# A change to a kernel

A Trainium2 kernel in raw Bass for eight cores. Each change is traced through the code before it is run; then its result is given, and at the end why.

## The inputs

From the reference program:

~~~python
D_MODEL = 1024
BATCH = 1
SEQ = 1024
DEPTH = 2
N_MIXERS = 4
HEAD_DIM = 64
N_HEADS = D_MODEL // HEAD_DIM
D_FF = 4 * D_MODEL
Q_BLOCK = 128
ROPE_THETA = 500000.0
ROT_DIM = HEAD_DIM // 4
RMS_EPS = 1e-6
NEG_INF = -1e30
FORCE_SCORE = 1e9
POOL_WINDOWS = (2, 4, 8, 16)
POOL_GROUP = D_MODEL // len(POOL_WINDOWS)
CONV_WIDTH = 3
NSA_KV_HEADS = 4
NSA_GROUP = N_HEADS // NSA_KV_HEADS
CMP_BLOCK = 32
CMP_STRIDE = 16
SLC_BLOCK = 64
SLC_TOPK = 16
WIN = 512
CMP_HIDDEN = 256
kernel_name = "hybrid_fox_pool_conv_nsa_trunk"
~~~

The reference program's inputs, by name, type and shape, before any split over the cores:

~~~text
x: float32 [1, 1024, 1024]
positions: int32 [1024]
l0_norm_mix: float32 [1024]
l0_fox_w_qkv: float32 [1024, 3072]
l0_fox_w_f: float32 [1024, 16]
l0_fox_b_f: float32 [16]
l0_fox_w_o: float32 [1024, 1024]
l0_norm_mlp: float32 [1024]
l0_mlp_w1: float32 [1024, 4096]
l0_mlp_w2: float32 [4096, 1024]
l1_norm_mix: float32 [1024]
l1_pool_w: float32 [4, 256, 256]
l1_pool_scale: float32 [1024]
l1_norm_mlp: float32 [1024]
l1_mlp_w1: float32 [1024, 4096]
l1_mlp_w2: float32 [4096, 1024]
l2_norm_mix: float32 [1024]
l2_conv_w_in: float32 [1024, 3072]
l2_conv_w: float32 [3, 1024]
l2_conv_w_out: float32 [1024, 1024]
l2_norm_mlp: float32 [1024]
l2_mlp_w1: float32 [1024, 4096]
l2_mlp_w2: float32 [4096, 1024]
l3_norm_mix: float32 [1024]
l3_nsa_w_in: float32 [1024, 2608]
l3_nsa_cmp_pe_k: float32 [32, 64]
l3_nsa_cmp_w1_k: float32 [2048, 256]
l3_nsa_cmp_w2_k: float32 [256, 64]
l3_nsa_cmp_pe_v: float32 [32, 64]
l3_nsa_cmp_w1_v: float32 [2048, 256]
l3_nsa_cmp_w2_v: float32 [256, 64]
l3_nsa_w_o: float32 [1024, 1024]
l3_norm_mlp: float32 [1024]
l3_mlp_w1: float32 [1024, 4096]
l3_mlp_w2: float32 [4096, 1024]
final_norm: float32 [1024]
~~~

## The kernel

This version passes the check below. Parts that the changes do not touch are left out, as marked.

~~~python
from contextlib import ExitStack
import numpy as np
import concourse.bass as bass
from concourse import mybir
F32 = mybir.dt.float32
F32R = mybir.dt.float32r
ACT = mybir.ActivationFunctionType
ALU = mybir.AluOpType
CORES = 8
T = 1024
D = 1024
P = 128
KD = D // P
HEADS = 16
HD = 64
PAIRS = HEADS // 2
FF = 4096
NF = FF // P
WINDOWS = (2, 4, 8, 16)
HALO = max(WINDOWS)
OWN = T // CORES
QN = OWN + HALO
Q2 = 2 * QN
# ... lines 24 to 31 stand in the diff
SCALE = HD ** -0.5
EPS = 1e-6
# ... lines 34 to 40 stand in the diff
STAT_AT = 14
O_EARLY = 2
O_AHEAD = 5
O_LAST = 4
GROUP = HALF // P
STACK = (slice(0, HALO), slice(32, 32 + HALO), slice(64, 64 + HALO))
# ... lines 47 to 55 left out
FIRST_LIMIT = 8
FIRST_AHEAD = 2
UP1_AHEAD = 15
TAIL_AHEAD = 8
def unit_order():
# ... lines 61 to 69 stand in the diff
        order += [("dn0", j, part) for part in range(NF // KD)]
        if j == POOL_AT:
            order.append(("pool", 0))
    order.append(("pool", 1))
    order += [("up1", c, kk) for kk in range(KPAIRS) for c in range(FIRST_GROUPS)]
    for c in range(FIRST_GROUPS, GROUPS):
        order += [("up1", c, kk) for kk in range(KPAIRS)]
        if c > FIRST_GROUPS:
            order += [("dn1", (c - FIRST_GROUPS - 1) * GROUP + i) for i in range(GROUP)]
    order += [("dn1", f) for f in range((GROUPS - FIRST_GROUPS - 1) * GROUP, NF)]
    return order
UNITS = unit_order()
U = {name: n for n, name in enumerate(UNITS)}
FIRST_B = U["o", 0]
UP1_ORDER = [name for name in UNITS if name[0] == "up1"]
def build(nc, weights, w_vg, x_t, x_own, b_f, gains, pool_scale, key_cols, mask, tri_in, ident_in, band_in, band_halo_in,
          gain_out, out):
    ctx = ExitStack()
    with ctx:
        def sem(name):
            return ctx.enter_context(nc.semaphore(name))
        base = (nc.sbuf_base + 31) // 32 * 32
        ctx.enter_context(nc.sbuf_tensor("arena", [P, ARENA // 4], F32))
        def at(name, shape, dt, off):
            return nc.alloc_sbuf_tensor_at(name, shape, dt, offset=base + off)
# ... lines 95 to 107 left out
        xr = at("residual", [P, KD * QN], F32, 7 * KB)
        sq_r = at("residual_squares", [P, KD * QN], F32, 7 * KB + 4608)
        GT = NT * HEADS
        tri, gate_z, gate_l, gate_a, gate_e = (at(n, [P, GT], F32, 7 * KB + 512 * i) for i, n in enumerate(
            ("lower_triangle", "gate_z", "gate_l", "gate_a", "gate_earlier")))
        keys_sb = at("key_cols", [P, 2 * NT], F32, 7 * KB + 2560)
        bf_sb = at("b_f", [P, HEADS], F32, 7 * KB + 2624)
# ... lines 115 to 121 stand in the diff
        RA = 112 * KB
        LP = 144 * KB
        x_stage = [at(f"x_stage{k}", [P, T], F32, LP + 4 * KB * k) for k in range(KD)]
        vg_raw = at("w_vg_raw", [P, KD * VG], F32, RA)
# ... lines 126 to 132 stand in the diff
        q_sb = [at(f"queries{i}", [P, QN], F32, HT + 576 * i) for i in range(2)]
        SC = HT + 4608
        sum_tmp = at("sum_tmp", [P, NT * Q2 // 2], F32, SC)
        max_all = at("max_all", [P, Q2], F32, SC + 4608)
        rstd_row = at("rstd_row", [P, QN], F32, SC + 5760)
# ... lines 138 to 141 left out
        idle_in = at("idle_operand", [P, HALF], F32, SC + 1024)
# ... lines 143 to 154 left out
        y_nat = at("y_nat", [P, D], F32, HT + 4 * KB)
        S2 = 198 * KB
# ... lines 157 to 159 left out
        z_stack = [at(f"pool_z_halo_parts{g}", [STACKED, 2 * P], F32R, off) for g, off in enumerate(
            (S2 + 1152, S2 + 3200, S2 + 6400, 1536))]
        y_sq = at("y_squares", [P, HALF], F32, S2)
        st_row = at("rstd_own_row", [P, QN], F32, S2 + 5760)
        st_ms = at("own_mean_square", [P, QN], F32, 1536)
# ... lines 165 to 180 stand in the diff
        ident_s, mask_s, gains_s, bf_s, tri_s = (sem(n) for n in ("ident_in", "mask_in", "gains_in", "bf_in", "tri_in"))
        keys_s, pscale_s, band_s, band_halo_s, xr_s, gout_s = (sem(n) for n in (
            "keys_in", "pscale_in", "band_in", "band_halo_in", "residual_in", "gain_row_in"))
# ... lines 184 to 189 stand in the diff
        consts_ready, e_zeroed, masked = sem("consts_ready"), sem("e_zeroed"), sem("masked")
        xg_hi, xg_lo, sq_done, sq_added = sem("xg_hi"), sem("xg_lo"), sem("sq_done"), sem("sq_added")
        stat_full, ms_done, rt_done, newton, rstd_done = (sem(n) for n in ("stat_full", "ms_done", "rt_done", "newton",
                                                                            "rstd_done"))
        diag_done, row_full, row_done = sem("diag_done"), sem("row_full"), sem("row_done")
        gate_step, gate_act = sem("gate_step"), sem("gate_act")
        col_full, ncol_done = sem("col_full"), sem("ncol_done")
        proj_full = sem("proj_full")
        v_done = sem("v_done")
        scale_done, k_done = sem("scale_done"), sem("k_done")
        q_half_done, q_step = sem("q_half_done"), sem("q_step")
        s_full, s_used, idle_ready = sem("s_full"), sem("s_used"), sem("idle_ready")
        max_step, max_done, sub_done, exp_done = sem("max_step"), sem("max_done"), sem("sub_done"), sem("exp_done")
        sum_step, sum_full, inv_done = sem("sum_step"), sem("sum_full"), sem("inv_done")
        pv_full, o_done, o_hi_done, o_lo_done = sem("pv_full"), sem("o_done"), sem("o_hi_done"), sem("o_lo_done")
        o_full, dn0_full, z_full = sem("o_full"), sem("dn0_full"), sem("z_full")
        x1_step, x2_step, x3_done = sem("x1_step"), sem("x2_step"), sem("x3_done")
        h_hi, h_lo, g_hi, g_lo, m_hi, m_lo = (sem(n) for n in ("h_hi", "h_lo", "g_hi", "g_lo", "m_hi", "m_lo"))
        sq1_step, sq2_done, sq2_added, sq3_done = (sem(n) for n in ("sq1_step", "sq2_done", "sq2_added", "sq3_done"))
        o_stat, dn0_stat, pool_stat = sem("o_stat"), sem("dn0_stat"), sem("pool_stat")
        inv1_step, inv3_step = sem("inv1_step"), sem("inv3_step")
        up_full, up_half, up_sum, up_relu, up_sq, hid_hi, hid_lo = (sem(n) for n in (
            "up_full", "up_half", "up_sum", "up_relu", "up_sq", "hid_hi", "hid_lo"))
        stacks_zeroed = sem("stacks_zeroed")
        z_hi_done, z_lo_done, z_twice_done, band_hi_done, band_lo_done, pooled = (sem(n) for n in (
            "z_hi_done", "z_lo_done", "z_twice_done", "band_hi_done", "band_lo_done", "pooled"))
        nat_full, nat_done = sem("nat_full"), sem("nat_done")
        relu1, sq1, turned, hid1_hi, hid1_lo = (sem(n) for n in ("relu1", "relu1_squared", "turned", "hid1_hi", "hid1_lo"))
        dn_full, y_sum, ss_done, fin_step, fin_rt = (sem(n) for n in ("dn_full", "y_sum", "ss_done", "fin_step", "fin_rt"))
        y_gain, y_done = sem("y_gain"), [sem(f"y_done{i}") for i in range(2)]
        y_out = [sem(f"y_out{i}") for i in range(2)]
        block = ctx.enter_context(nc.Block())
# ... lines 222 to 234 stand in the diff
                proj_banks.append(K1_BANK)
            elif name[0] == "v":
                proj_banks.append(LATER_V_BANKS[name[2]])
            else:
                proj_banks.append(9 - next(b for b in reversed(proj_banks) if b in (4, 5)))
        def proj_bank(n):
            return proj_banks[n]
        PV_BANKS, SUM_BANKS = [6] * (PAIRS - 1) + [4], [6] * (PAIRS - 1) + [5]
        def score_psum(t, half):
            return bank(t // 2 % 2 * 2 + half)[:, t % 2 * QN:(t % 2 + 1) * QN]
# ... lines 245 to 253 left out
        SS = VG + 16
        def xr_cols(j, first=0):
# ... lines 256 to 261 left out
        def used(u):
            name = UNITS[u]
            what = name[0]
            if what in "vkq":
                last = {"v": ("v", name[1], NT - 1), "k": ("k", name[1], 1), "q": name}[what]
                return proj_full, PROJ[last] + 1
            if what == "o":
                return o_full, name[1] + 1
            if what == "up0":
                return up_full, name[1] // 2 + 1
            if what == "dn0":
                parts = NF // KD - 1
                return (dn0_used, parts * name[1] + name[2] + 1) if name[2] < parts else (dn0_full, name[1] + 1)
            if what == "pool":
                return z_full, 2 * name[1] + 2
            if what == "up1":
                return up1_used, UP1_ORDER.index(name) + 1
            return dn1_used, name[1] + 1
        def split_limits():
# ... lines 281 to 291 left out
            limits["up1", FIRST_GROUPS - 1] = limits["first"] + FIRST_AHEAD
            for c in range(FIRST_GROUPS, GROUPS):
                limits["up1", c] = U["up1", c, KPAIRS - 1] + 1 + UP1_AHEAD
            limits["up1", GROUPS - 1] = U["dn1", (GROUPS - FIRST_GROUPS - 1) * GROUP] + TAIL_AHEAD
            for c in range(GROUPS - FIRST_GROUPS, GROUPS):
                limits["tail", c] = limits["up1", GROUPS - 1] + GROUP * (c - GROUPS + FIRST_GROUPS + 1)
            limits["tail", GROUPS - 1] = len(UNITS)
            return limits
        LIMIT = split_limits()
        @block.sync
# ... lines 302 to 321 stand in the diff
                        sp.wait_ge(proj_full, len(proj))
                    elif b < RING_B:
                        sp.wait_ge(pv_full, PAIRS)
                    else:
                        sp.wait_ge(*used(u - RING_B))
                    s = w_in_b[b % RING_B]
                sp.dma_start(slot_of(u)[0][:, :], weights[u]).then_inc(s, 16)
            for n, (k, c0, c1) in enumerate(X_PIECES):
                sp.dma_start(x_stage[k][:, c0:c1], x_t[k][:, c0:c1]).then_inc(x_in[n], 16)
                if k:
                    c = slice(k * VG, (k + 1) * VG)
                    sp.dma_start(vg_raw[:, c], w_vg[k]).then_inc(vg_in[k], 16)
            load_unit(0)
            sp.dma_start(ident[:, :], ident_in).then_inc(ident_s, 16)
            sp.dma_start(mask_sb[:, :], mask).then_inc(mask_s, 16)
            sp.dma_start(bf_sb[:, :], b_f.to_broadcast([P, HEADS])).then_inc(bf_s, 16)
            sp.dma_start(keys_sb[:, :], key_cols).then_inc(keys_s, 16)
            sp.dma_start(tri[:, :], tri_in).then_inc(tri_s, 16)
            sp.dma_start(pscale_sb[:, :], pool_scale).then_inc(pscale_s, 16)
            sp.dma_start(band[:, :], band_in).then_inc(band_s, 16)
            sp.dma_start(band_halo[:, :], band_halo_in).then_inc(band_halo_s, 16)
            for u in range(1, RING_A):
                load_unit(u)
            for u in range(RING_A, len(UNITS)):
                load_unit(u)
                if u == RING_A + 1:
                    sp.wait_ge(ncol_done, 1)
                    sp.dma_start(xr[:, :], x_own).then_inc(xr_s, 16)
                if u == U["up1", FIRST_GROUPS, 0]:
                    sp.wait_ge(dn0_full, KD)
                    sp.dma_start(gain_row[:, :], gain_out.to_broadcast([P, D])).then_inc(gout_s, 16)
            for i in range(2):
                sp.wait_ge(y_done[i], 1)
                sp.dma_start(out[:, i * HALF:(i + 1) * HALF], y_nat[:, i * HALF:(i + 1) * HALF]).then_inc(y_out[i], 16)
            for i in range(2):
                sp.wait_ge(y_out[i], 16)
        @block.gpsimd
        def _(gp):
            gp.memset(ones[:, :], 1.0).then_inc(consts_ready, 1)
            gp.memset(idle_in[:, :], 1.0).then_inc(idle_ready, 1)
            gp.memset(gate_e[:, 0:HEADS], 0.0).then_inc(e_zeroed, 1)
            for p in range(PAIRS):
                gp.wait_ge(max_step, 3 * p + 3)
                gp.partition_all_reduce(max_all[:, :], max_tmp[p % 2][:, 0:Q2], P, bass.bass_isa.ReduceOp.max).then_inc(max_done, 1)
# ... lines 366 to 380 left out
                else:
                    gp.wait_ge(sq2_added, j - 1)
                gp.wait_ge(sq2_done, j + 1)
                gp.tensor_tensor(sq_r[:, 0:QN], sq_r[:, 0:QN], sq_r[:, j * QN:(j + 1) * QN], ALU.add).then_inc(sq2_added, 1)
# ... lines 385 to 392 stand in the diff
        @block.scalar
        def _(act):
            split_at = [0]
            def split_until(n):
                for u in range(split_at[0], min(n, len(UNITS))):
                    raw, _, hi = slot_of(u)
                    split_wait(act, u)
                    act.activation(hi[:, :], raw[:, :], ACT.Copy).then_inc(w_hi, 1)
                    split_at[0] = u + 1
            def root(i, n, ms, rt):
                act.wait_ge(ms_done, i + 1)
                act.activation(rt[:, 0:n], ms[:, 0:n], ACT.Sqrt).then_inc(rt_done, 1)
            def v_part(q, t):
                n = PROJ["v", q, t]
# ... lines 407 to 415 stand in the diff
                act.wait_ge(proj_full, n + 1)
                act.activation(k_sb[:, c * HALF:(c + 1) * HALF], bank(proj_bank(n)), ACT.Copy).then_inc(k_done, 1)
            def q_halves(p):
                n = PROJ["q", p]
# ... lines 420 to 422 left out
                act.activation(q_half[:, :], ps[:, proj_bank(n) * HALF + QN:proj_bank(n) * HALF + Q2], ACT.Copy).then_inc(q_half_done, 1)
            act.dma_start(gain_sb[:, :], gains).then_inc(gains_s, 16)
            act.dma_start(vg_raw[:, 0:VG], w_vg[0]).then_inc(vg_in[0], 16)
# ... lines 426 to 428 left out
            for n, (k, c0, c1) in enumerate(X_PIECES):
                act.wait_ge(x_in[n], 16)
                act.activation(xg[:, k * T + c0:k * T + c1], x_stage[k][:, c0:c1], ACT.Copy, scale=gain_sb[:, k:k + 1]).then_inc(xg_hi, 1)
                if n == 0 or k:
                    c = slice(k * VG, (k + 1) * VG)
                    act.wait_ge(vg_in[k], 16)
                    act.activation(vg_hi[:, c], vg_raw[:, c], ACT.Copy).then_inc(vg_hi_done, 1)
# ... lines 436 to 446 left out
            act.activation(gate_l[:, :], gate_z[:, :], ACT.Abs).then_inc(gate_act, 1)
# ... lines 448 to 452 left out
            act.activation(rstd_row[:, :], bank(6)[:, 2 * P - QN:2 * P], ACT.Copy).then_inc(row_done, 1)
# ... lines 454 to 464 left out
            def attn_out(pair):
                act.wait_ge(o_done, pair + 1)
                act.activation(o_t[:, pair * Q2:pair * Q2 + QN], o_f32[:, :], ACT.Copy).then_inc(o_hi_done, 1)
            def probs(p, h):
                act.wait_ge(sub_done, 2 * p + h + 1)
                c = slice(h * NT * Q2 // 2, (h + 1) * NT * Q2 // 2)
                act.activation(logit[p % 2][:, c], logit[p % 2][:, c], ACT.Exp).then_inc(exp_done, 1)
# ... lines 472 to 496 left out
            k_part(2, 1)
            for p in range(2, PAIRS):
                act.wait_ge(pv_full, p - 1)
                for t in range(NT):
# ... lines 501 to 527 stand in the diff
                    attn_out(p)
            for j in range(KD):
                split_until(LIMIT["o", j])
                act.wait_ge(x1_step, 2 * j + 2)
                act.activation(h_t[:, j * Q2:j * Q2 + QN], xr[:, xr_cols(j)], ACT.Copy, scale=gain_sb[:, KD + j:KD + j + 1]).then_inc(h_hi, 1)
            def hid_part(i):
                act.wait_ge(up_sq, i + 1)
                act.activation(tokens3(hid, Q2, 2 * i, 2 * i + 2, 0, QN), act_sb[i % 3][:, :].rearrange("p (b n) -> p b n", n=QN),
                               ACT.Copy).then_inc(hid_hi, 1)
            act.activation(fin[:, 6:7], ones[:, 0:1], ACT.Sqrt).then_inc(consts_ready, 1)
            for i in range(NF // 2):
# ... lines 539 to 542 left out
                act.activation(half_sb[i % 2][:, :].rearrange("p (b n) -> p b n", n=QN), up_banks(i)[1], ACT.Copy).then_inc(up_half, 1)
# ... lines 544 to 552 left out
            def z_part(g):
# ... lines 554 to 556 left out
                act.activation(z_stack[g][STACK[0], :], halo, ACT.Copy).then_inc(z_hi_done, 1)
                act.activation(z_hi[:, g * 2 * P:(g + 1) * 2 * P], own, ACT.Copy).then_inc(z_hi_done, 1)
                act.wait_ge(z_hi_done, 2 * g + 1)
                act.activation(z_stack[g][STACK[2], :], z_stack[g][STACK[0], :].bitcast(F32), ACT.Copy).then_inc(z_twice_done, 1)
# ... lines 561 to 575 left out
            for c in BAND_HALVES:
                act.activation(band_hi[:, c], band[:, c], ACT.Copy, scale=pool_rstd[:, 0:1]).then_inc(band_hi_done, 1)
                if c.start == 0:
                    act.wait_ge(stacks_zeroed, len(WINDOWS) + 1)
                    for r in STACK[0:2]:
                        act.activation(band_stack[r, :], band_halo[:, :], ACT.Copy, scale=pool_rstd[0:HALO, 1:2]).then_inc(band_hi_done, 1)
# ... lines 582 to 616 left out
            for b in range(2):
                act.wait_ge(y_sum, b + 1)
                act.activation(y_sq[:, :], y_nat[:, b * HALF:(b + 1) * HALF], ACT.Square, accum_out=fin[:, b:b + 1]).then_inc(ss_done, 1)
# ... lines 620 to 625 left out
            act.activation(y_nat[:, 0:HALF], y_nat[:, 0:HALF], ACT.Copy, scale=fin[:, 6:7]).then_inc(y_done[0], 1)
        @block.vector
        def _(dve):
            split_at = [0]
            def split_until(n):
                for u in range(split_at[0], min(n, len(UNITS))):
                    raw, lo, hi = slot_of(u)
                    dve.wait_ge(w_hi, u + 1)
                    dve.tensor_tensor(lo[:, :], raw[:, :], hi[:, :].bitcast(F32), ALU.subtract).then_inc(w_lo, 1)
                    split_at[0] = u + 1
            def rstd(i, full, src, n, ms, rt, r0, nw, dst):
                dve.wait_ge(*full)
                dve.tensor_scalar(ms[:, 0:n], src, 1.0 / D, EPS, ALU.mult, ALU.add).then_inc(ms_done, 1)
# ... lines 639 to 647 left out
                dve.tensor_tensor(dst, r0[:, 0:n], nw[:, 0:n], ALU.mult).then_inc(rstd_done, 1)
            def q_scaled(p):
                dve.wait_ge(q_half_done, p + 1)
                dve.tensor_tensor(q_sb[p % 2][:, :], bank(proj_bank(PROJ["q", p]), QN), q_half[:, :], ALU.add).then_inc(q_step, 1)
                dve.wait_ge(q_step, 2 * p + 1)
                if p == 0:
                    dve.wait_ge(row_done, 1)
# ... lines 655 to 670 left out
            squares_sum(KD - 1)
            split_until(1)
            rstd(0, (stat_full, 1), bank(V0_ORDER[0])[:, SS:SS + NT], NT, *(tok_stat[:, i * NT:(i + 1) * NT] for i in range(4)),
                 rstd_col[:, :])
            g3 = lambda a: a[:, :].rearrange("p (t h) -> p t h", h=HEADS)
# ... lines 676 to 682 stand in the diff
            gate_rows(4, 8)
            dve.wait_ge(proj_full, NT)
            gate_rows(0, 4)
            dve.wait_ge(gate_step, 2)
            dve.wait_ge(bf_s, 16)
            dve.tensor_tensor(g3(gate_z), g3(gate_z), bf_sb[:, :].unsqueeze(1).broadcast_to([P, NT, HEADS]),
# ... lines 689 to 696 left out
            dve.scalar_tensor_tensor(g3(gate_a), g3(gate_z), 0.0, valid, ALU.min, ALU.mult).then_inc(gate_step, 1)
            dve.wait_ge(gate_act, 3)
            dve.tensor_tensor(g3(gate_l), g3(gate_l), valid, ALU.mult).then_inc(gate_step, 1)
# ... lines 700 to 704 left out
            for t in range(NT - 1):
                c = slice(t * HEADS, (t + 1) * HEADS)
                dve.wait_ge(gate_step, 6 + t)
                dve.tensor_tensor(gate_e[:, c.stop:c.stop + HEADS], gate_e[:, c], gate_a[:, c], ALU.add).then_inc(gate_step, 1)
            split_until(4)
            dve.wait_ge(col_full, 1)
            dve.tensor_tensor(g3(ncol), penalty, bank(COL_BANK, GT).rearrange("p (t h) -> p t h", h=HEADS), ALU.subtract).then_inc(ncol_done, 1)
# ... lines 712 to 714 left out
            def attn_out(p):
                dve.wait_ge(inv_done, p + 1)
                dve.wait_ge(pv_full, p + 1)
# ... lines 718 to 724 left out
            def maximum(p):
# ... lines 726 to 733 left out
                for step in range(3):
# ... lines 735 to 738 left out
                    dve.tensor_tensor(max_tmp[p % 2][:, 0:n], a[:, 0:n], a[:, n:2 * n], ALU.max).then_inc(max_step, 1)
# ... lines 740 to 770 left out
            for p in range(2, PAIRS):
                maximum(p)
                if p < PAIRS - 1:
                    attn_part(p - 2)
                    inverse_sums(p - 1)
# ... lines 776 to 786 stand in the diff
                    shifted(p, 0)
                    shifted(p, 1)
                    sums(p)
                    split_until(FIRST_B + 3)
# ... lines 791 to 793 left out
                    split_until(FIRST_B + 4)
# ... lines 795 to 797 left out
            for j in range(KD):
                x = xr[:, xr_cols(j)]
                dve.wait_ge(o_full, j + 1)
                for half in range(2):
                    if half:
                        dve.wait_ge(x1_step, 2 * j + 1)
                    dve.tensor_tensor(x, bank(O_BANKS[j])[:, half * QN:(half + 1) * QN], x, ALU.add).then_inc(x1_step, 1)
                split_until(LIMIT["o", j])
                dve.wait_ge(h_hi, j + 1)
                dve.scalar_tensor_tensor(h_t[:, j * Q2 + QN:(j + 1) * Q2], x, gain_sb[:, KD + j:KD + j + 1],
                                         h_t[:, j * Q2:j * Q2 + QN].bitcast(F32), ALU.mult, ALU.subtract).then_inc(h_lo, 1)
            def hid_part(i):
                dve.wait_ge(hid_hi, i + 1)
                dve.tensor_tensor(tokens3(hid, Q2, 2 * i, 2 * i + 2, QN, Q2), act_sb[i % 3][:, :].rearrange("p (b n) -> p b n", n=QN),
                                  tokens3(hid, Q2, 2 * i, 2 * i + 2, 0, QN).bitcast(F32), ALU.subtract).then_inc(hid_lo, 1)
            for i in range(NF // 2):
# ... lines 814 to 822 left out
                if i == STAT_AT // 2 + 2:
                    dve.wait_ge(o_stat, 1)
                    dve.tensor_scalar(st_ms[:, :], bank(O_STAT_BANK, QN), 1.0 / D, EPS, ALU.mult, ALU.add).then_inc(inv1_step, 1)
# ... lines 826 to 835 left out
            for j in range(KD):
# ... lines 837 to 841 left out
                for half in range(2):
                    dve.wait_ge(x2_step, 3 * j + 1 + half)
                    dve.tensor_tensor(x, both_sb[:, half * QN:(half + 1) * QN], x, ALU.add).then_inc(x2_step, 1)
# ... lines 845 to 886 left out
            dve.tensor_scalar(fin[:, 4:5], bank(POOL_STAT_BANK, 1), 1.0 / D, EPS, ALU.mult, ALU.add).then_inc(inv3_step, 1)
# ... lines 888 to 909 left out
            dve.tensor_scalar(ms, ms, 1.0 / D, EPS, ALU.mult, ALU.add).then_inc(fin_step, 1)
# ... lines 911 to 922 left out
        def _(pe):
            xg_hi_t = lambda k, c0, n: xg[:, k * T + c0:k * T + c0 + n]
            xg_lo_t = lambda k, c0, n: xg[:, (KD + k) * T + c0:(KD + k) * T + c0 + n]
            def bank_free(n):
                if proj_bank(n) < 4:
                    pe.wait_ge(s_used, 2 * NT * (V_PAIR[proj[n][1]] + 1) - 4 * (proj_bank(n) < 2))
                    return
                name = proj[max(m for m in range(n) if proj_bank(m) == proj_bank(n))]
                pe.wait_ge(*{"v": lambda: (v_done, NT * name[1] + (V0_ORDER.index(name[2]) if name[1] == 0 else name[2]) + 1),
                             "k": lambda: (k_done, 2 * name[1] + name[2] + 1),
# ... lines 933 to 949 stand in the diff
                for k in range(KD):
                    value_step(q, t, k)
            def key_step(p, c, k):
                n = PROJ["k", p, c]
                u = U["k", p]
                _, lo, hi = slot_of(u)
                if k == 0:
                    bank_free(n)
                    if c == 0:
                        pe.wait_ge(w_lo, u + 1)
# ... lines 960 to 962 left out
                mm = pe.matmul(bank(proj_bank(n)), lo[:, w], xg_hi_t(k, c * HALF, HALF), start=False, stop=(k == KD - 1))
                if k == KD - 1:
                    mm.then_inc(proj_full, 1)
# ... lines 966 to 968 left out
            def queries(p):
# ... lines 970 to 972 left out
                _, lo, hi = slot_of(u)
                pe.wait_ge(w_lo, u + 1)
                both = xg[:, :].rearrange("p (h k t) -> p h k t", h=2, k=KD)
                for k in range(KD):
# ... lines 977 to 981 left out
                    pe.matmul(bank(proj_bank(n), QN), lo[:, w], xg_hi_t(k, FIRST_Q, QN), start=False, stop=False)
                    if k:
                        mm = wide()
                mm.then_inc(proj_full, 1)
            def sums(p):
                pe.wait_ge(sum_step, 3 * p + 3)
# ... lines 988 to 994 stand in the diff
                mm.then_inc(sum_full, 1)
            def scores(p):
                pe.wait_ge(q_step, 2 * p + 2)
                if p == 0:
                    pe.wait_ge(ncol_done, 1)
                for c in range(2):
                    pe.wait_ge(k_done, 2 * p + c + 1)
                    for b in (2 * c, 2 * c + 1):
# ... lines 1003 to 1010 stand in the diff
                                mm = pe.matmul(score_psum(t, half), k_sb[r, t * P:(t + 1) * P], q_sb[p % 2][r, :], start=True, stop=True)
                        mm.then_inc(s_full, 1)
                    if p < PAIRS - 1:
                        for k in range(4 * c, 4 * c + 4):
# ... lines 1015 to 1034 stand in the diff
                wide = lambda: pe.matmul(dst[:, 0:Q2], hi[:, w], src[:, k * Q2:(k + 1) * Q2], start=first, stop=last)
                if first:
                    wide()
                mm = pe.matmul(dst[:, 0:QN], lo[:, w], src[:, k * Q2:k * Q2 + QN], start=False, stop=False)
                return mm if first else wide()
            def idle(b, n, src):
                for _ in range(n):
# ... lines 1042 to 1063 left out
            for k in range(1, KD):
# ... lines 1065 to 1067 left out
                for t in V0_ORDER:
                    pe.matmul(bank(t, VG), xg_hi_t(k, t * P, P), vg_hi[:, c], start=False, stop=False)
                    pe.matmul(bank(t, VG), xg_lo_t(k, t * P, P), vg_hi[:, c], start=False, stop=False)
                    mm = pe.matmul(bank(t, VG), xg_hi_t(k, t * P, P), vg_lo[:, c], start=False, stop=(k == KD - 1))
                    if k == KD - 1:
                        mm.then_inc(proj_full, 1)
                        if t == V0_ORDER[STAT_BEHIND]:
                            pe.wait_ge(sq_added, KD - 1)
                            for n in range(NT):
                                mm = pe.matmul(bank(V0_ORDER[0])[:, SS + n:SS + n + 1], sq_sum[:, n * P:(n + 1) * P], ones[:, 0:1],
                                               start=True, stop=True)
                            mm.then_inc(stat_full, 1)
            keys(0, 0)
            pe.wait_ge(diag_done, 1)
            pe.wait_ge(v_done, V0_ORDER.index(6) + 1)
# ... lines 1083 to 1085 left out
            pe.wait_ge(v_done, NT)
# ... lines 1087 to 1090 left out
            for p in range(PAIRS):
                scores(p)
                if p < PAIRS - 1:
                    if p:
                        sums(p - 1)
                    queries(p + 1)
# ... lines 1097 to 1109 stand in the diff
            pe.wait_ge(s_used, 2 * NT * PAIRS)
            def attn_product(j, k):
                u = U["o", j]
                _, lo, hi = slot_of(u)
                if k == 0:
                    pe.wait_ge(w_lo, u + 1)
                if j == 0 or k == PAIRS - 1:
                    pe.wait_ge(o_lo_done, k + 1)
                mm = token_step(bank(O_BANKS[j]), slice(k * P, (k + 1) * P), lo, hi, o_t, k, k == 0, k == PAIRS - 1)
                if k == PAIRS - 1:
                    mm.then_inc(o_full, 1)
# ... lines 1121 to 1128 left out
            def up(f, k):
                i, half = divmod(f, 2)
                u = U["up0", f]
                _, lo, hi = slot_of(u)
                if k == 0:
                    pe.wait_ge(w_lo, u + 1)
# ... lines 1135 to 1138 left out
                mm = token_step(bank(2 * (i % 3) + half), slice(k * P, (k + 1) * P), lo, hi, h_t, k, k == 0, k == KD - 1)
                if half and k == KD - 1:
                    mm.then_inc(up_full, 1)
# ... lines 1142 to 1150 left out
            def pool_product(g):
                u = U["pool", g // 2]
                _, lo, hi = slot_of(u)
                pe.wait_ge(w_lo, u + 1)
                pe.wait_ge(g_lo, 2 * g + 2)
                pe.wait_ge(up_sum, NF // 2)
                for out_z, first, last in zip(z_psum(g), (HALO, 0), (QN, HALO)):
                    for kt in range(2):
# ... lines 1159 to 1163 left out
                        mm = pe.matmul(out_z, x_hi, lo[:, c], start=False, stop=(kt == 1))
                mm.then_inc(z_full, 1)
# ... lines 1166 to 1182 left out
            for j in range(KD):
                if j >= 2:
                    pe.wait_ge(x2_step, 3 * (j - 2) + 1)
                for part in range(NF // KD):
                    u = U["dn0", j, part]
                    _, lo, hi = slot_of(u)
                    pe.wait_ge(w_lo, u + 1)
                    for kk in range(KD):
# ... lines 1191 to 1193 left out
                        mm = token_step(bank(DN0_BANKS[j % 2]), slice(kk * P, (kk + 1) * P), lo, hi, hid, k, k == 0, k == NF - 1)
# ... lines 1195 to 1198 left out
            def stat(first, last, start):
                for i, c in enumerate((HALO, 0)):
                    mm = pe.matmul(bank(DN0_STAT_BANKS[i], 1), sq_r[:, first + c:first + c + P], ones[:, 0:1], start=start, stop=last)
# ... lines 1202 to 1210 left out
            def up_group(c, k):
                u = U["up1", c, k // 2]
                _, lo, hi = slot_of(u)
# ... lines 1214 to 1221 left out
                mm = pe.matmul(bank(c % 4), x_hi, lo[:, w], start=False, stop=(k == KD - 1))
                if k % 2:
                    mm.then_inc(up1_used, 1)
            def turn(c):
# ... lines 1226 to 1232 left out
                for i in range(GROUP):
                    mm = pe.transpose(bank(4 + c % 2)[:, i * P:(i + 1) * P], hid_nat[c % 3][:, i * P:(i + 1) * P], ident[:, :])
                mm.then_inc(turned, 1)
            def down(c):
                last = c == GROUPS - 1
                for n, (i, b) in enumerate([(i, b) for b in range(2) for i in range(GROUP)] if last else
# ... lines 1239 to 1241 left out
                    _, lo, hi = slot_of(u)
# ... lines 1243 to 1250 left out
                    mm = pe.matmul(bank(6 + b), h_hi_t, lo[:, cols], start=False, stop=(f == NF - 1))
                    if f == NF - 1:
                        mm.then_inc(dn_full, 1)
                    elif b and not last:
                        mm.then_inc(dn1_used, 1)
# ... lines 1256 to 1271 left out
            for j in range(KD):
                mm = pe.transpose(bank(4 + j // 4)[:, j % 4 * P:(j % 4 + 1) * P], xr[:, xr_cols(j, HALO)], ident[:, :])
                if j % 4 == 3:
                    mm.then_inc(nat_full, 1)
            for c in range(FIRST_GROUPS, GROUPS):
                for k in range(KD):
                    up_group(c, k)
                if c == FIRST_GROUPS:
                    pe.wait_ge(nat_done, 2)
                    pe.wait_ge(sq3_done, KD)
                    for k in range(KD):
                        mm = pe.matmul(bank(POOL_STAT_BANK, 1), sq_r[:, k * OWN:(k + 1) * OWN], ones[:, 0:1], start=(k == 0),
                                       stop=(k == KD - 1))
                    mm.then_inc(pool_stat, 1)
# ... lines 1286 to 1292 left out
def host_constants(core):
    first = (CORES - 1 - core) * OWN
# ... lines 1295 to 1299 left out
    token = np.arange(OWN) + core * OWN
    s, t = np.arange(-HALO, OWN)[:, None], np.arange(OWN)[None, :]
    band = np.stack([np.where((s <= t) & (s > t - w), 1.0 / np.minimum(token + 1, w), 0) - (s == t) for w in WINDOWS], 1)
    band = (band * there[FIRST_Q:, None, None]).astype(np.float32)
    return {"mask": np.ascontiguousarray(mask, np.float32), "key_cols": key_cols,
            "band": np.ascontiguousarray(band[HALO:].reshape(OWN, -1)),
            "band_halo": np.ascontiguousarray(band[:HALO, :, :HALO].reshape(HALO, -1)),
            "tri": np.triu(np.ones((P, P), np.float32)), "ident": np.eye(P, dtype=np.float32)}
def weight_units(w_qkv, w_o, w1_0, w2_0, w_pool, w1_1, w2_1):
# ... lines 1309 to 1315 stand in the diff
        "up0": lambda f: tiles(w1_0, f * P, P),
        "dn0": lambda j, part: tiles(w2_0[part * D:(part + 1) * D], j * P, P),
        "pool": lambda i: tiles(w_pool[2 * i:2 * i + 2].reshape(4 * P, 2 * P), 0, 2 * P),
        "up1": lambda c, kk: tiles(w1_1[kk * 2 * P:(kk + 1) * 2 * P], c * HALF, HALF),
        "dn1": lambda f: w2_1[f * P:(f + 1) * P],
    }
    return np.stack([cut[name[0]](*name[1:]) for name in UNITS])
def kernel(**inputs):
    import concourse.bacc as _bacc
    from concourse.bass_utils import run_bass_kernel_spmd as _run
    v = {name: np.asarray(a) for name, a in inputs.items()}
    columns = lambda a: np.ascontiguousarray(a.reshape(-1, P).T)
# ... lines 1328 to 1334 stand in the diff
        "pool_scale": columns(v["l1_pool_scale"]),
        "gain_out": np.ascontiguousarray(v["final_norm"].reshape(1, D)),
    }
    cores = []
    for core in range(CORES):
        n = (core + 1) * OWN
        x = np.zeros((T, D), np.float32)
# ... lines 1342 to 1356 left out
~~~

## The check

Each version is built for the chip and then run in the instruction-level simulator with its race detector on. The run must end, and the outputs must be finite and agree with the reference within bounds. A version can fail by a data race, a semaphore race, a deadlock, NaN or inf, wrong values, a read of memory that it has not written, or a refusal by the build. The simulator fills memory that was never written with NaN and refuses most reads of bytes that still belong to an earlier tile.

## Change 1, to the kernel above

~~~diff
--- before.py
+++ after.py
@@ -24,8 +24,10 @@
 FIRST_Q = T - QN
 NT = T // P
 HALF = 512
-VQ = 256
-VG = VQ + HEADS
+V_WIDTHS = (384, 384, 256)
+V_FIRST = (0, 3, 6)
+V_BEHIND = 2
+VG = V_WIDTHS[0] + HEADS
 V0_ORDER = (4, 5, 6, 7, 0, 1, 2, 3)
 X_PIECES = [(0, HALF, HALF + 2 * P), (0, HALF + 2 * P, T), (0, 0, HALF)] + [(k, 0, T) for k in range(1, KD)]
 FIRST_PIECES = len(X_PIECES) - KD + 1
@@ -34,7 +36,7 @@
 NEG = -1e30
 KB = 1024
 ARENA = 206 * KB
-RING_A, RING_B = 4, 16
+RING_A, RING_B = 5, 16
 SQ_BUFS = 3
 STAT_BEHIND = 0
 SPLIT_AHEAD = 14
@@ -61,9 +63,9 @@
     order = [("k", 0), ("q", 0)]
     for p in range(PAIRS - 1):
         order += [("q", p + 1), ("k", p + 1)]
-        if p in (2, 4):
-            order += [("v", p // 2, 0), ("v", p // 2, 1)]
-    order += [("v", 3, 0), ("v", 3, 1)]
+        if p == V_BEHIND:
+            order += [("v", 1, i) for i in range(3)]
+    order += [("v", 2, 0), ("v", 2, 1)]
     order += [("o", j) for j in range(KD)]
     order += [("up0", f) for f in range(NF)]
     for j in range(KD):
@@ -115,7 +117,7 @@
         XG = 16 * KB
         xg = at("x_gain_parts", [P, 2 * KD * T], F32R, XG)
         VK = 80 * KB
-        v_sb = at("values", [P, NT * VQ], F32, VK)
+        v_sb = [at(f"values{g}", [P, NT * n], F32, VK + off) for g, (n, off) in enumerate(zip(V_WIDTHS, (0, 20 * KB, 0)))]
         k_sb = at("keys", [P, T], F32, VK + 16 * KB)
         sq_x = [at(f"x_squares{i}", [P, T], F32, VK + 16 * KB + 4 * KB * i) for i in range(SQ_BUFS)]
         sq_sum = at("x_squares_sum", [P, T], F32, VK + 28 * KB)
@@ -126,7 +128,7 @@
         vg_lo = at("w_vg_lo", [P, KD * VG], F32R, RA)
         vg_hi = at("w_vg_hi", [P, KD * VG], F32R, RA + 4 * KD * VG)
         logit = [at(f"logit{i}", [P, NT * Q2], F32, LP + 9216 * i) for i in range(2)]
-        max_tmp = [at(f"max_tmp{i}", [P, NT * Q2 // 2], F32, LP + 18432 + 9216 * i) for i in range(2)]
+        max_tmp = [at(f"max_tmp{i}", [P, NT * Q2 // 2], F32, LP + 18432 + 4608 * i) for i in range(2)]
         OT = 180 * KB
         o_t = at("attn_out_parts", [P, PAIRS * Q2], F32R, OT)
         HT = 189 * KB
@@ -165,16 +167,21 @@
         def ring_slot(n, off):
             return (at(f"w_raw{n}", [P, 1024], F32, off), at(f"w_lo{n}", [P, 1024], F32R, off),
                     at(f"w_hi{n}", [P, 1024], F32R, off + 4 * KB))
-        ring_a = [ring_slot(f"a{i}", RA + 8 * KB * i) for i in range(RING_A)]
-        a_places = [RA + 8 * KB * ((FIRST_B + i + RING_A - 1) % RING_A) for i in range(RING_A)]
+        A_PLACES = [RA + 8 * KB * i for i in range(4)] + [LP + 27648]
+        ring_a = [ring_slot(f"a{i}", off) for i, off in enumerate(A_PLACES)]
+        wide_a = at("w_three", [P, 3 * 2048], F32R, RA)
+        def place_a(u):
+            return (u + 2) % RING_A
+        a_left = [u for u in range(FIRST_B - RING_A, FIRST_B) if place_a(u) < 4]
+        a_places = [A_PLACES[place_a(u)] for u in a_left]
         b_places = a_places[0:2] + [VK + 24 * KB, VK + 16 * KB] + a_places[2:4] + [XG + 8 * KB * i for i in range(8)]
         b_places += [VK, VK + 8 * KB]
         ring_b = [ring_slot(f"b{i}", off) for i, off in enumerate(b_places)]
-        slot_q0 = ring_slot("q0", LP + 18432)
+        slot_first = [ring_slot("k0", OT), ring_slot("q0", LP + 18432)]
         def slot_of(u):
-            if u == 1:
-                return slot_q0
-            return ring_a[(u + RING_A - 1) % RING_A] if u < FIRST_B else ring_b[(u - FIRST_B) % RING_B]
+            if u < 2:
+                return slot_first[u]
+            return ring_a[place_a(u)] if u < FIRST_B else ring_b[(u - FIRST_B) % RING_B]
         ps = ctx.enter_context(nc.psum_tensor("acc", [P, 8 * HALF], F32))
         def bank(b, n=HALF):
             return ps[:, b * HALF:b * HALF + n]
@@ -184,6 +191,7 @@
         x_in = [sem(f"x_in{i}") for i in range(len(X_PIECES))]
         vg_in = [sem(f"w_vg_in{i}") for i in range(KD)]
         vg_hi_done, vg_lo_done = sem("w_vg_hi"), sem("w_vg_lo")
+        w_in_first = [sem(f"w_in_first{i}") for i in range(2)]
         w_in_a = [sem(f"w_in_a{i}") for i in range(RING_A)]
         w_in_b = [sem(f"w_in_b{i}") for i in range(RING_B)]
         w_hi, w_lo, dn0_used, up1_used, dn1_used = (sem(n) for n in ("w_hi", "w_lo", "dn0_used", "up1_used", "dn1_used"))
@@ -222,13 +230,13 @@
         proj = [("v", 0, t) for t in V0_ORDER] + [("k", 0, 0), ("q", 0), ("k", 0, 1)]
         for p in range(PAIRS - 1):
             proj += [("k", p + 1, 0), ("q", p + 1), ("k", p + 1, 1)]
-            if p in (2, 4):
-                proj += [("v", p // 2, t) for t in range(NT)]
-        proj += [("v", 3, t) for t in range(NT)]
+            if p == V_BEHIND:
+                proj += [("v", 1, t) for t in range(NT)]
+        proj += [("v", 2, t) for t in range(NT)]
         PROJ = {name: n for n, name in enumerate(proj)}
         K1_BANK, COL_BANK = 7, 3
         LATER_V_BANKS = (4, 5, 0, 1, 2, 3, 4, 5)
-        V_PAIR = {1: 2, 2: 4, 3: PAIRS - 1}
+        V_PAIR = {1: V_BEHIND, 2: PAIRS - 1}
         proj_banks = list(V0_ORDER)
         for name in proj[NT:]:
             if name[0] == "k" and name[2]:
@@ -302,20 +310,20 @@
         def _(sp):
             def load_unit(u):
                 if u < FIRST_B:
-                    if u >= RING_A:
+                    if u >= RING_A + 2:
                         sp.wait_ge(*used(u - RING_A))
                     elif u == 1:
                         sp.wait_ge(sq_done, KD - 1)
                         sp.wait_ge(xg_lo, FIRST_PIECES + KD - 2)
                     elif u:
                         sp.wait_ge(proj_full, NT)
-                    s = w_in_a[(u + RING_A - 1) % RING_A]
+                    s = w_in_first[u] if u < 2 else w_in_a[place_a(u)]
                 else:
                     b = u - FIRST_B
                     if b < 2:
-                        sp.wait_ge(*used(u - RING_A))
+                        sp.wait_ge(*used(a_left[b]))
                     elif b == 2:
-                        sp.wait_ge(row_done, 1)
+                        sp.wait_ge(pv_full, V_FIRST[2])
                     elif b == 3:
                         sp.wait_ge(s_full, NT // 2 * PAIRS)
                     elif b < RING_B - 2:
@@ -385,8 +393,10 @@
             gp.wait_ge(dn0_full, KD)
             gp.memset(band_stack[:, :].bitcast(F32), 0.0).then_inc(stacks_zeroed, 1)
         def split_wait(eng, u):
-            if u < FIRST_B:
-                eng.wait_ge(w_in_a[(u + RING_A - 1) % RING_A], 16 * (u // RING_A + 1))
+            if u < 2:
+                eng.wait_ge(w_in_first[u], 16)
+            elif u < FIRST_B:
+                eng.wait_ge(w_in_a[place_a(u)], 16 * len(range(2, u + 1)[::-RING_A]))
             else:
                 b = u - FIRST_B
                 eng.wait_ge(w_in_b[b % RING_B], 16 * (b // RING_B + 1))
@@ -407,9 +417,10 @@
                 act.wait_ge(proj_full, n + 1)
                 if q == 0:
                     act.wait_ge(gate_step, 1 if t >= 4 else 2)
-                elif t == 0:
-                    act.wait_ge(pv_full, 2 * q)
-                act.activation(v_sb[:, t * VQ:(t + 1) * VQ], bank(proj_bank(n), VQ), ACT.Copy,
+                elif q == 2 and t == 0:
+                    act.wait_ge(pv_full, V_FIRST[1])
+                w = V_WIDTHS[q]
+                act.activation(v_sb[q][:, t * w:(t + 1) * w], bank(proj_bank(n), w), ACT.Copy,
                                scale=rstd_col[:, t:t + 1]).then_inc(v_done, 1)
             def k_part(p, c):
                 n = PROJ["k", p, c]
@@ -501,27 +512,27 @@
                     logits(p, t)
                 if p < PAIRS - 1:
                     attn_out(p - 2)
-                    split_until(U["k", p + 1] + 3)
+                    split_until(U["k", p + 1] + (4 if p == V_BEHIND else 3))
                     k_part(p + 1, 0)
                     q_halves(p + 1)
                     probs(p, 0)
                     probs(p, 1)
                     k_part(p + 1, 1)
-                    if p in (2, 4):
+                    if p == V_BEHIND:
                         for t in range(NT):
-                            v_part(p // 2, t)
+                            v_part(1, t)
                             if t == 3:
-                                split_until(U["v", p // 2, 1] + 3)
+                                split_until(U["v", 1, 2] + 3)
                 else:
                     attn_out(p - 2)
                     for t in range(3):
-                        v_part(3, t)
+                        v_part(2, t)
                     probs(p, 0)
                     probs(p, 1)
                     for t in range(3, 5):
-                        v_part(3, t)
+                        v_part(2, t)
                     for t in range(5, NT):
-                        v_part(3, t)
+                        v_part(2, t)
                     split_until(FIRST_B + 3)
                     attn_out(p - 1)
                     split_until(FIRST_B + 5)
@@ -676,7 +687,7 @@
             per_tile = lambda a: a.unsqueeze(2).broadcast_to([P, NT, HEADS])
             valid, penalty = per_tile(keys_sb[:, 0:NT]), per_tile(keys_sb[:, NT:2 * NT])
             def gate_rows(t0, t1):
-                dve.tensor_tensor(g3(gate_z)[:, t0:t1], ps[:, :].rearrange("p (t n) -> p t n", n=HALF)[:, t0:t1, VQ:VG],
+                dve.tensor_tensor(g3(gate_z)[:, t0:t1], ps[:, :].rearrange("p (t n) -> p t n", n=HALF)[:, t0:t1, V_WIDTHS[0]:VG],
                                   rstd_col[:, t0:t1].unsqueeze(2).broadcast_to([P, t1 - t0, HEADS]), ALU.mult).then_inc(gate_step, 1)
             dve.wait_ge(rstd_done, 1)
             dve.wait_ge(proj_full, 4)
@@ -776,11 +787,11 @@
                     q_scaled(p + 1)
                     shifted(p, 0)
                     shifted(p, 1)
-                    split_until(U["k", p + 1] + 3)
+                    split_until(U["k", p + 1] + (4 if p == V_BEHIND else 3))
                     sums(p)
                     attn_out(p - 1)
-                    if p in (2, 4):
-                        split_until(U["v", p // 2, 1] + 3)
+                    if p == V_BEHIND:
+                        split_until(U["v", 1, 2] + 3)
                 else:
                     attn_part(p - 2)
                     inverse_sums(p - 1)
@@ -933,17 +944,24 @@
                              "q": lambda: (q_step, 2 * name[1] + 1)}[name[0]]())
             def value_step(q, t, k):
                 n = PROJ["v", q, t]
-                dst = bank(proj_bank(n), VQ)
-                u = U["v", q, k // 4]
-                _, lo, hi = slot_of(u)
-                c = slice(k % 4 * VQ, (k % 4 + 1) * VQ)
+                dst = bank(proj_bank(n), V_WIDTHS[q])
                 if k == 0:
                     bank_free(n)
-                if t == 0 and k % 4 == 0:
-                    pe.wait_ge(w_lo, u + 1)
-                pe.matmul(dst, xg_hi_t(k, t * P, P), hi[:, c], start=(k == 0), stop=False)
-                pe.matmul(dst, xg_lo_t(k, t * P, P), hi[:, c], start=False, stop=False)
-                mm = pe.matmul(dst, xg_hi_t(k, t * P, P), lo[:, c], start=False, stop=(k == KD - 1))
+                if q == 1:
+                    dst = dst.rearrange("p (s n) -> p s n", s=3)
+                    slots = wide_a[:, :].rearrange("p (s n) -> p s n", s=3)
+                    lo, hi = slots[:, :, k * P:(k + 1) * P], slots[:, :, 1024 + k * P:1024 + (k + 1) * P]
+                    if t == 0 and k == 0:
+                        pe.wait_ge(w_lo, U["v", 1, 2] + 1)
+                else:
+                    u = U["v", 2, k // 4]
+                    c = slice(k % 4 * V_WIDTHS[2], (k % 4 + 1) * V_WIDTHS[2])
+                    lo, hi = (w[:, c] for w in slot_of(u)[1:])
+                    if t == 0 and k % 4 == 0:
+                        pe.wait_ge(w_lo, u + 1)
+                pe.matmul(dst, xg_hi_t(k, t * P, P), hi, start=(k == 0), stop=False)
+                pe.matmul(dst, xg_lo_t(k, t * P, P), hi, start=False, stop=False)
+                mm = pe.matmul(dst, xg_hi_t(k, t * P, P), lo, start=False, stop=(k == KD - 1))
                 if k == KD - 1:
                     mm.then_inc(proj_full, 1)
             def values(q, t):
@@ -988,7 +1006,7 @@
                 if SUM_BANKS[p] in PV_BANKS[:p]:
                     pe.wait_ge(o_done, p)
                 if p == PAIRS - 1:
-                    pe.wait_ge(v_done, NT * (PAIRS // 2))
+                    pe.wait_ge(v_done, NT * len(V_WIDTHS))
                 for half in range(2):
                     mm = pe.matmul(sum_psum(p)[half * HD:(half + 1) * HD, :], ones[:, 0:HD], sum_tmp[:, half * QN:(half + 1) * QN],
                                    start=True, stop=True)
@@ -1003,8 +1021,8 @@
                         done = NT // 2 * p + b
                         if done >= 2:
                             pe.wait_ge(s_used, 4 * (done - 1))
-                        if p in (3, 5) and b < 2:
-                            pe.wait_ge(v_done, NT * (p // 2) + LATER_V_BANKS.index(2 * b + 1) + 1)
+                        if p == V_BEHIND + 1 and b < 2:
+                            pe.wait_ge(v_done, NT + LATER_V_BANKS.index(2 * b + 1) + 1)
                         for t in (2 * b, 2 * b + 1):
                             for half in range(2):
                                 r = slice(half * HD, (half + 1) * HD)
@@ -1015,20 +1033,21 @@
                             key_step(p + 1, 0, k)
                     else:
                         for k in range(KD):
-                            value_step(3, c, k)
+                            value_step(2, c, k)
             def weighted_values(p):
                 if PV_BANKS[p] in PV_BANKS[:p]:
                     pe.wait_ge(o_done, p)
                 if PV_BANKS[p] == SUM_BANKS[p]:
                     pe.wait_ge(inv_done, p + 1)
                 out_v = bank(PV_BANKS[p], QN)
+                g = max(i for i, first in enumerate(V_FIRST) if first <= p)
                 for t in range(NT):
-                    pe.wait_ge(v_done, NT * (p // 2) + t + 1 if p > 1 else NT)
+                    pe.wait_ge(v_done, NT * g + t + 1 if g else NT)
                     if t % 4 == 0:
                         pe.wait_ge(exp_done, 2 * p + t // 4 + 1)
                     for half in range(2):
-                        c, q = t * VQ + p % 2 * P + half * HD, t * Q2 + half * QN
-                        mm = pe.matmul(out_v[half * HD:(half + 1) * HD, :], v_sb[:, c:c + HD], logit[p % 2][:, q:q + QN],
+                        c, q = t * V_WIDTHS[g] + (p - V_FIRST[g]) * P + half * HD, t * Q2 + half * QN
+                        mm = pe.matmul(out_v[half * HD:(half + 1) * HD, :], v_sb[g][:, c:c + HD], logit[p % 2][:, q:q + QN],
                                        start=(t == 0), stop=(t == NT - 1))
                 mm.then_inc(pv_full, 1)
             def token_step(dst, w, lo, hi, src, k, first, last):
@@ -1097,13 +1116,13 @@
                     keys(p + 1, 1)
                     if p:
                         weighted_values(p - 1)
-                    if p in (2, 4):
+                    if p == V_BEHIND:
                         for t in range(NT):
-                            values(p // 2, t)
+                            values(1, t)
                 else:
                     sums(p - 1)
                     for t in range(2, NT):
-                        values(3, t)
+                        values(2, t)
                     weighted_values(p - 1)
                     sums(p)
                     weighted_values(p)
@@ -1309,7 +1328,8 @@
     def tiles(w, c0, n):
         return w.reshape(-1, P, w.shape[1])[:, :, c0:c0 + n].transpose(1, 0, 2).reshape(P, -1)
     cut = {
-        "v": lambda q, half: tiles(w_qkv[half * HALF:(half + 1) * HALF], 2 * D + q * VQ, VQ),
+        "v": lambda g, i: (tiles(w_qkv, 2 * D + V_FIRST[1] * P + i * P, P) if g == 1 else
+                           tiles(w_qkv[i * HALF:(i + 1) * HALF], 2 * D + V_FIRST[2] * P, V_WIDTHS[2])),
         "k": lambda p: tiles(w_qkv, D + p * P, P),
         "q": lambda p: tiles(w_qkv, p * P, P),
         "o": lambda j: tiles(w_o, j * P, P),
@@ -1328,7 +1348,7 @@
     shared = {
         "weights": weight_units(v["l0_fox_w_qkv"], v["l0_fox_w_o"], v["l0_mlp_w1"], v["l0_mlp_w2"], v["l1_pool_w"],
                                 v["l1_mlp_w1"], v["l1_mlp_w2"]),
-        "w_vg": np.ascontiguousarray(np.concatenate([v["l0_fox_w_qkv"][:, 2 * D:2 * D + VQ], v["l0_fox_w_f"]], 1)
+        "w_vg": np.ascontiguousarray(np.concatenate([v["l0_fox_w_qkv"][:, 2 * D:2 * D + V_WIDTHS[0]], v["l0_fox_w_f"]], 1)
                                      .reshape(KD, P, VG)),
         "b_f": np.ascontiguousarray(v["l0_fox_b_f"].reshape(1, HEADS)),
         "gains": np.concatenate([columns(v[n]) for n in ("l0_norm_mix", "l0_norm_mlp", "l1_norm_mix", "l1_norm_mlp")], 1),
~~~

### Trace

1. Inventory, in diff order:
- Value groups become 384/384/256 columns; VG goes from 272 to 400.
- RING_A becomes 5.
- Unit order: three ("v",1,i) units after p=2, two ("v",2,i) at the end.
- v_sb becomes three tensors at VK, VK+20K and VK.
- max_tmp stride becomes 4608.
- Ring A gains a place at LP+27648, `wide_a` covers places 0–2, and units 0 and 1 get their own slots.
- `w_in_first` is new; proj order and V_PAIR change.
- load_unit and split_wait have new waits and counts.
- ACT v_part, split limits, gate_rows, DVE splits.
- PE value_step, sums, scores, weighted_values, main loop.
- Host cuts.

2. Unit numbers. k0,q0=0,1; q1,k1=2,3; q2,k2=4,5; q3,k3=6,7; v1=8,9,10; q4,k4=11,12; q5,k5=13,14; q6,k6=15,16; q7,k7=17,18; v2=19,20. FIRST_B=21. `place_a(u)=(u+2)%5`: 2→4, 3→0, 4→1, 5→2, 6→3, 7→4, 8→0, 9→1, 10→2. So v1 sits in places 0,1,2, contiguous at RA, as `wide_a` of 3*2048 floats (24 KiB) expects. Each slot has lo in its first 1024 floats and hi in the next, matching `1024 + k * P`.

3. Early memory. vg_lo is 8*400*4=12800 bytes and vg_hi ends at RA+25600. Old unit 0 stood at RA+24K and would have collided; it now stands at OT (180–188 KiB), past x_stage, which ends at 176 KiB. o_t takes OT only in attn_out(0), behind pv_full, so PE has finished k0. Unit 1 at LP+18432 covers x_stage4..6 and keeps its two waits: sq_done 7 and xg_lo 9.

4. Is unit 2 at 171–179 KiB safe over x_stage6 and 7? It waits `proj_full, NT`. The first increment at k=7 comes from V0_ORDER[0], after which PE waits sq_added 7 before the other seven. Reaching 8 therefore implies that every square and every split input is done. Units 3–6 at RA..RA+32K need vg free, and the same wait gives it.

5. Ring A reuse. `u >= RING_A + 2`: unit 7 waits used(2) and shares place 4. Unit 11 waits used(6), place 3. Unit 13 waits used(8), which is proj_full past ("v",1,7), place 0. Unit 20 waits used(15), place 2. Counts: `range(2,u+1)[::-5]` has length 1 at u=2 and u=6, 2 at u=7 and u=11, 4 at u=20 (20,15,10,5). Each agrees with the number of loads on that place's semaphore, and a reload is issued only after the earlier load was waited for and consumed.

6. Does widening the split deadlock at p=2? ACT runs split_until(7+4=11), needing units 8, 9, 10, released by k1, q2 and k2, all projected during PE's p=0 and p=1. DVE follows with 11. PE then runs scores(2), sums(1), queries(3), keys(3,1), weighted_values(1) and values(1,t) with `w_lo` 11. ACT's next split to 13 at t==3 needs unit 11 (after q3) and unit 12 (after k3), both issued before the values. DVE reaches 13 after attn_out(1), whose pv_full 2 precedes values. No cycle. At p=3 the split to 15 needs units 13 and 14, freed by values(1,7) in p=2. At p=6 the split to 21 covers both v2 units before scores(7).

7. PSUM banks. Group 1 at p=2 uses (4,5,0,1,2,3,4,5); banks 0–3 wait s_used 48, less 4 for banks 0 and 1. scores(3) waits v_done 8+3+1=12 before banks 0,1 and 8+5+1=14 before 2,3. These are the drains of t=3 and t=5. k4's bank 4 waits for ("v",1,6), v_done 15. Group 2: t=0 waits k_done 15, and t=6 waits v_done 17. sums(7) in bank 5 waits v_done 24, all of them. Group 0 has VG=400 and SS=416, with eight stat columns ending at 424, inside 512.

8. value_step for q=1: dst is 384 columns viewed [P,3,128], rhs is [P,3,128] with slot step 2048, and k selects 128 columns within each slot. Host `tiles(..., 2*D+384+i*128, P)` lays out k*128 columns, so s is pair 3+i. The group 2 cut has four k blocks of 256 at 2D+768, matching `k % 4 * 256`. The single w_lo wait of 11 covers all three slots, lo and hi, because DVE waits w_hi per unit.

9. Values memory. v_sb[0] is VK..VK+12K, k_sb VK+16K..20K, v_sb[1] VK+20K..32K, v_sb[2] VK..VK+8K. Does v_sb[1] land on live squares? sq_x and sq_sum end with PE's statistics, well before ("v",1,0) on PE, where MATMULs complete in program order as the Trainium skill's TensorE page states; ACT waits proj_full for that product. v_sb[2] overwrites v_sb[0] after pv_full 3, its last reader being pair 2. Whether an unprinted tensor lives in VK+8K..12K or 176–179 KiB cannot be seen; those lines are left out.

10. weighted_values: g=0 for p 0–2, 1 for 3–5, 2 for 6–7; waits are 8, 8+t+1 and 16+t+1. Column t*W+(p-first)*128+half*64 reaches 7*384+256+64+63=3071, the last element. For p=7 it reaches 7*256+128+127=2047. Both fit.

11. Handover to ring B. a_left=[16,18,19,20], places 3,0,1,2. b=0 and b=1 wait for used(16) and used(18). b=2 at VK+24K waits pv_full 6, the last reader of v_sb[1]. b=3 at VK+16K overlaps k_sb and v_sb[1]'s first 4 KiB; its s_full 32 comes after scores(7), and SP already passed pv_full 6. b=4 and 5 take places 1 and 2 after proj_full at len(proj). The last two wait pv_full 8. ACT asks for these units only at p=7 or later, after they can load.

12. max_tmp: 8*288/2*4=4608 bytes, so the new stride packs exactly; the pair ends at LP+27648, where place 4 begins. q0's slot under both is consumed before pair 0's scores. xr's load is now issued after unit 6; ncol_done needs only DVE splits of units 0–3, so SP is not part of a loop.

13. Forecast: every printed access closes. The riskiest is ring slot b=2 over v_sb[1], closed by `sp.wait_ge(pv_full, V_FIRST[2])`. The remaining doubt is unprinted allocations under the widened v_sb[0], the OT slot and place 4.

Verdict before the run: it passes the check (chance of passing: 82 in 100).

### Result

The version read memory that it had not written, or went out of bounds.

~~~text
RuntimeError: Attempt to read data for sbuf tensor w_three_152 (id: 110) accessed memory that's potentially conflicting with
  - w_hia0_139 (line 96, 
~~~

## Trying a fix

The message refuses a read through `w_three_152` of bytes that belong to `w_hia0_139`; the rest is cut. `value_step(1, 0, 0)` reads `hi` first, floats 1024 to 1151 of each slot of `wide_a`. Slot 0 is `place_a(8)`; its hi half was written by ACT through the separate tensor `w_hia0`. The change added `wide_a` as one more tensor at RA, and nothing writes through that name, so waits and addresses can be right and the read still refused. The lo reads and slots 1 and 2 have the same slip. The repair must make writer and reader use one tensor while keeping the three-slot operand. Taking the lo and hi of places 0 to 2 as slices of `wide_a` does so at the definition and cures every such read; splitting the matmul would discard that operand and complicate its start flags.

~~~diff
--- before.py
+++ after.py
@@ -169,6 +169,8 @@
                     at(f"w_hi{n}", [P, 1024], F32R, off + 4 * KB))
         A_PLACES = [RA + 8 * KB * i for i in range(4)] + [LP + 27648]
-        ring_a = [ring_slot(f"a{i}", off) for i, off in enumerate(A_PLACES)]
         wide_a = at("w_three", [P, 3 * 2048], F32R, RA)
+        ring_a = [(at(f"w_rawa{i}", [P, 1024], F32, off), wide_a[:, 2048 * i:2048 * i + 1024],
+                   wide_a[:, 2048 * i + 1024:2048 * (i + 1)]) for i, off in enumerate(A_PLACES[:3])]
+        ring_a += [ring_slot(f"a{i}", off) for i, off in enumerate(A_PLACES) if i >= 3]
         def place_a(u):
             return (u + 2) % RING_A
~~~

ACT and DVE now write hi and lo through `w_three`, and both narrow and wide reads use that owner. Addresses, sizes and waits stay as they were. Slicing a slice is already done in `score_psum`. The new risk is ownership kept per whole tensor, since a raw load covers one lo slice while others are live; `vg_raw` under `vg_lo` likely already relies on byte ownership. A later fault past this first wide product may also be hidden. Chance of passing: 82 in 100.

The patched version passed the check.

The run confirms that sharing one tensor in places 0 to 2 passes the check; the patched version was not run on a chip. Waits, addresses and operands are unchanged, so the patch only quiets the check. It gives up no overlap and no part of the change. `value_step` could instead read the `slot_of` tensors in separate products. The forecast's writes through `w_three` hold for places 0 to 2 only; its `vg_raw` precedent guesses at left-out lines.

## Why change 1 failed

The deciding rule is stated by the check and shown by the message: most reads are refused while their bytes belong to another tensor, whatever waits precede them. Before the change, `value_step` took its operands with `_, lo, hi = slot_of(u)`, the tensors that ACT and DVE had written, so the ownership was right without any extra care.

A chip would likely be unharmed (not run). The code gives the same bytes, and the wait for 11 comes after all three DVE splits, each of which waited for `w_hi`.

The trace in hindsight. Step 8 stopped short; what it states about columns and waits holds. It checked columns, slot step and host layout, then closed with "The single w_lo wait of 11 covers all three slots, lo and hi". That settles when the bytes are ready, but not under which tensor they were written. Step 2 had already accepted the alias: "contiguous at RA, as `wide_a` of 3*2048 floats (24 KiB) expects". Both assumed that equal addresses suffice.

The diff showed enough to foresee this: naming the writer of `wide_a` would have given none.

Step 13's "every printed access closes" is therefore false, and its riskiest place, ring slot b=2, was the wrong one. The patched version passed with the unit numbers, load counts and waits of steps 2, 5 and 7 unchanged.

To carry over. When a change adds a second allocation over existing slots so that one operand can span them, find a write through that new tensor before its first read; correct waits and identical addresses do not satisfy a check that tracks bytes by tensor.
